# A change to a kernel

A Trainium2 kernel in Tile for eight cores. Each change is traced through the code before it is run; then its result is given, and at the end why.

## The inputs

From the reference program:

~~~python
D_MODEL = 2048
BATCH = 1
SEQ = 512
DEPTH = 1
MEM_LEN = 256
HEAD_DIM = 128
MOBA_HEADS = 8
MOBA_BLOCK = 256
MOBA_TOPK = 3
MOBA_Q_CHUNK = 16
DIL_CONFIGS = ((128, 1), (512, 4), (2048, 16))
DIL_HEADS_PER_GROUP = 4
MEM_HEADS = 4
MEM_HEAD_DIM = 256
ROPE_THETA = 10000.0
RMS_EPS = 1e-6
NEG = -1e30
N_BRANCH = 3
W_A = MOBA_HEADS * HEAD_DIM
W_B_QKV = len(DIL_CONFIGS) * DIL_HEADS_PER_GROUP * HEAD_DIM
W_B_OUT = DIL_HEADS_PER_GROUP * HEAD_DIM
W_M = MEM_HEADS * MEM_HEAD_DIM
IN_SPLITS = (W_A, W_A, W_A, W_A, W_B_QKV, W_B_QKV, W_B_QKV, W_B_OUT, W_M, W_M, N_BRANCH * D_MODEL)
IN_WIDTH = sum(IN_SPLITS)
kernel_name = "hybrid_moba_dilated_memory_gated"
_drawn_inputs = setup_float32
def setup_float32(seed: int = 0) -> dict:
    key = jax.random.key(0)
    ks = jax.random.split(key, 11)
    f32 = jnp.float32
    x = jax.random.normal(ks[0], (BATCH, SEQ, D_MODEL), f32)
    mem = jax.random.normal(ks[1], (BATCH, MEM_LEN, D_MODEL), f32)
    norm_in_g = 1.0 + 0.05 * jax.random.normal(ks[2], (DEPTH, D_MODEL), f32)
    norm_mem_g = 1.0 + 0.05 * jax.random.normal(ks[3], (D_MODEL,), f32)
    w_in = jax.random.normal(ks[4], (DEPTH, D_MODEL, IN_WIDTH), f32) * D_MODEL ** -0.5
    w_mem_kv = jax.random.normal(ks[5], (DEPTH, D_MODEL, 2 * W_M), f32) * D_MODEL ** -0.5
    w_proj_a = jax.random.normal(ks[6], (DEPTH, W_A, D_MODEL), f32) * W_A ** -0.5
    w_proj_b = jax.random.normal(ks[7], (DEPTH, W_B_OUT, D_MODEL), f32) * W_B_OUT ** -0.5
    w_proj_m = jax.random.normal(ks[8], (DEPTH, W_M, D_MODEL), f32) * W_M ** -0.5
    w_out = jax.random.normal(ks[9], (DEPTH, D_MODEL, D_MODEL), f32) * D_MODEL ** -0.5
    norm_final_g = 1.0 + 0.05 * jax.random.normal(ks[10], (D_MODEL,), f32)
    return {"x": x, "mem": mem, "norm_in_g": norm_in_g, "norm_mem_g": norm_mem_g,
            "w_in": w_in, "w_mem_kv": w_mem_kv, "w_proj_a": w_proj_a, "w_proj_b": w_proj_b,
            "w_proj_m": w_proj_m, "w_out": w_out, "norm_final_g": norm_final_g}
def setup_float32(seed=0):
    import zlib
    import numpy as np
    out = dict(_drawn_inputs(seed))
    spreads = {}
    factors = {'norm_in_g': 7.58, 'norm_mem_g': 8.0}
    for name, (base, spread) in spreads.items():
        noise = np.random.default_rng([zlib.crc32(name.encode()), seed]).standard_normal(out[name].shape)
        drawn = base * np.exp(spread * noise) if base else spread * noise
        out[name] = __import__('jax').numpy.asarray(drawn.astype(out[name].dtype))
    for name, factor in factors.items():
        out[name] = (out[name] * factor).astype(out[name].dtype)
    return out
def setup_inputs():
    return {k: jnp.asarray(v).astype(jnp.bfloat16) for k, v in setup_float32(0).items()}
~~~

## The kernel

This version passes the check below.

~~~python
import numpy as np
import ml_dtypes
from concourse import bass, mybir
from concourse.libnrt import PhysicalAddress, get_dma_mask_from_physical, logical_to_physical_core_id
BF, F16, F32 = mybir.dt.bfloat16, mybir.dt.float16, mybir.dt.float32
AF = mybir.ActivationFunctionType
OP = mybir.AluOpType
AX = mybir.AxisListType
ALL8 = ("core_a", "core_b", "hbm")
P = 128
NK = 16
D = 2048
EPS = 1e-6
NEG = -1e30
QA, KA, VA, ZA, QB, KB, VB, ZB, QM, ZM, GT = (
    0, 1024, 2048, 3072, 4096, 5632, 7168, 8704, 9216, 10240, 11264)
def input_shard_spec():
    return {
        "w_proj_a": (None, None, ALL8),
        "w_proj_b": (None, None, ALL8),
        "w_proj_m": (None, None, ALL8),
        "w_out": (None, None, ALL8),
        "w_mem_kv": (None, None, ALL8),
        "mem": (None, ALL8, None),
        "norm_final_g": (ALL8,),
    }
def _tables():
    pos = np.arange(512)
    seq = 2 * (pos % 256) + pos // 256
    half = 64
    inv = (np.float32(10000.0) ** (-np.arange(half, dtype=np.float32) / np.float32(half))).astype(np.float32)
    ang = (seq.astype(np.float32)[:, None] * inv[None, :]).astype(np.float32)
    cos = np.cos(ang).astype(np.float32).T
    sin = np.sin(ang).astype(np.float32).T
    rope = np.concatenate([np.concatenate([cos, cos], 0), np.concatenate([sin, sin], 0)], 1)
    perm = np.zeros((P, P), np.float32)
    for m in range(64):
        perm[m + 64, m] = -1.0
        perm[m, m + 64] = 1.0
    ident = np.eye(P, dtype=np.float32)
    s_q = seq.reshape(4, P)
    mask_a = np.zeros((P, 4, 512), np.float32)
    for qt in range(4):
        mask_a[:, qt, :] = np.where(seq[None, :] <= s_q[qt][:, None], 0.0, NEG)
    mask_b = np.zeros((2, P, 1536), np.float32)
    for par in range(2):
        own = 2 * np.arange(256) + par
        for t in range(2):
            sq = own[t * P:(t + 1) * P][:, None]
            allk = seq if t else np.concatenate([seq[0:128], seq[256:384]])
            ownk = own[: (t + 1) * P]
            parts = []
            for keys, win, dil in ((allk, 128, 1), (ownk, 512, 4), (ownk, 2048, 16)):
                dl = sq - keys[None, :]
                parts.append(np.where((dl >= 0) & (dl % dil == 0) & (dl <= win), 0.0, NEG))
            full = np.concatenate(parts, 1)
            if t == 0:
                mask_b[par, :, 0:512] = full
            else:
                mask_b[par, :, 512:1536] = full
    bf = ml_dtypes.bfloat16
    return (rope.astype(np.float16), perm.astype(np.float16), ident,
            mask_a.reshape(P, 2048).astype(bf), mask_b.reshape(2 * P, 1536).astype(bf))
def kernel(tc, ins, outs):
    nc = tc.nc
    out = outs[0][0]
    x, mem, w = ins["x"][0], ins["mem"][0], ins["w_in"][0]
    rope_np, perm_np, ident_np, mask_a_np, mask_b_np = _tables()
    rope_d = nc.inline_tensor(rope_np, name="rope_tab")
    perm_d = nc.inline_tensor(perm_np, name="perm_tab")
    ma_d = nc.inline_tensor(mask_a_np, name="mask_a_tab")
    mb_d = nc.inline_tensor(mask_b_np, name="mask_b_tab")
    pid = nc.sync.partition_id()
    vpid = nc.vector.partition_id()
    vpar, vpair = vpid % 2, vpid // 2
    par = pid % 2
    pair = pid // 2
    c128 = lambda base: bass.ds(base + pid * P, P)
    h128 = lambda base: bass.ds(base + pair * P, P)
    groups = [list(range(8))]
    RW = 272
    with (
        tc.sbuf_pool(name="one", bufs=1) as one,
        tc.sbuf_pool(name="wp", bufs=8) as wpool,
        tc.sbuf_pool(name="wk", bufs=2) as wk,
        tc.psum_pool(name="ps", bufs=1) as ps,
    ):
        def acc(n=512):
            return ps.tile([P, n], F32, name="acc", tag="acc", bufs=6)
        def tp(shape, dt):
            return ps.tile(shape, dt, name="tp", tag="tp", bufs=2)
        xv = x.rearrange("(ih p two) d -> p two ih d", two=2, p=P)
        xr = x.rearrange("(i two) (h n) -> two h i n", two=2, h=2)
        wv = w.rearrange("(k p) c -> p k c", p=P)
        wg = one.tile([P, NK, 2, 256], BF, name="wg", tag="wg")
        def load_wg(k0):
            for k in (k0, k0 + 8):
                for i, br in ((0, 0), (1, 2)):
                    nc.sync.dma_start(out=wg[:, k:k + 4, i], in_=wv[:, k:k + 4, bass.ds(GT + br * D + pid * 256, 256)])
        def load_w(src, sl, wide=False):
            n = 256 if wide else P
            t = wpool.tile([P, NK, n], BF, name="w2" if wide else "w", tag="w2" if wide else "w", bufs=2 if wide else 7)
            nc.sync.dma_start(out=t[:], in_=src[:, :, sl])
            return t
        def load_at(dst, sl):
            nc.sync.dma_start(out=dst, in_=wv[:, :, sl])
            return dst
        engines = mybir.EngineType
        front = tc.manual_schedule(engines={engines.PE, engines.DVE, engines.Activation, engines.Pool, engines.SP})
        front.__enter__()
        fr = one.tile([P, 4096], BF, name="fr", tag="ms")
        xt, mt = fr[:, 0:1024], fr[:, 1024:1536]
        gmat = one.tile([32, P], BF, name="gmat")
        nc.scalar.dma_start(out=mt, in_=mem.rearrange("r (q c) -> (r q) c", q=4))
        for h in range(2):
            nc.sync.dma_start(out=xt[h * 64:(h + 1) * 64, :],
                              in_=xr[bass.ds(pid // 4, 1), h, bass.ds((pid % 4) * 64, 64), :].rearrange("o i n -> (o i) n"))
        epst = one.tile([P, 1], F32, name="epst")
        nc.gpsimd.memset(epst[:], EPS)
        warm0 = one.tile([P, 1], F32, name="warm0")
        nc.scalar.activation(out=warm0[:], in_=epst[:], func=AF.Sqrt)
        nc.scalar.dma_start(out=gmat[0:16, :], in_=ins["norm_in_g"][0].rearrange("(k p) -> k p", p=P))
        nc.scalar.dma_start(out=gmat[16:32, :], in_=ins["norm_mem_g"][:].rearrange("(k p) -> k p", p=P))
        load_wg(0)
        onh = one.tile([P, 512], F16, name="onh")
        nc.gpsimd.memset(onh[:], 1.0)
        idh = one.tile([P, P], F16, name="idh")
        nc.gpsimd.affine_select(out=idh[:], in_=onh[:, 0:P], pattern=[[1, P]], compare_op=OP.is_equal, fill=0.0,
                                base=0, channel_multiplier=-1)
        sum2 = one.tile([P, 2, 64], F32, name="sum2")
        sum4 = one.tile([P, 32, 4], F32, name="sum4")
        hT = one.tile([P, 4, 8, 256], F16, name="hT", tag="hT")
        mT = one.tile([P, 8, 512], F16, name="mT", tag="mT")
        hO = one.tile([P, 4, 4, 256], F16, name="hO")
        mkva = one.tile([P, 8, 512], F16, name="mkva")
        kv0a = one.tile([P, 8, 512], F16, name="kv0a", tag="kv0a")
        ks = [2 * c + a + 8 * h for c in range(4) for a in range(2) for h in range(2)]
        slot = lambda k: ((k % 8) // 2, (k % 2) * 2 + k // 8)
        def hk(k, r0=0, r1=8):
            c, f = slot(k)
            return hT[:, c, r0:r1, f * 64:(f + 1) * 64]
        def hok(k):
            c, f = slot(k)
            return hO[:, c, f, :]
        def mhk(k):
            o = (k % 4) * 4 + k // 4
            return mT[:, :, o * 32:(o + 1) * 32]
        early = tc.collective(replica_groups=groups, shared_outs=[hT[:], mT[:], kv0a[:], mkva[:]], sems=7, stream="early")
        cc = early.__enter__()
        rouse = acc()
        def warm_pe(n):
            for _ in range(n):
                nc.tensor.matmul(rouse[:], lhsT=onh[:, 0:P], rhs=onh[:], start=True, stop=True)
        warm_pe(3)
        gcol = one.tile([P, 32], F32, name="gcol")
        for b in range(2):
            nc.vector.tensor_tensor(out=sum2[:, b, :], in0=idh[:, 0:64], in1=idh[:, 64:128], op=OP.add)
        nc.gpsimd.memset(sum4[:], 1.0)
        nc.gpsimd.affine_select(out=sum4[:], in_=sum4[:], pattern=[[-4, 32], [0, 4]], compare_op=OP.is_ge, fill=0.0,
                                base=0, channel_multiplier=1)
        nc.gpsimd.affine_select(out=sum4[:], in_=sum4[:], pattern=[[4, 32], [0, 4]], compare_op=OP.is_ge, fill=0.0,
                                base=3, channel_multiplier=-1)
        ss = one.tile([P, 4], F32, name="ss")
        xn16, mn16 = xt.bitcast(F16), mt.bitcast(F16)
        xsend, msend = fr[:, 2048:3072].bitcast(F16), fr[:, 3072:3584].bitcast(F16)
        def sq(src, o, eng):
            junk = wk.tile([P, 512], BF, name="junk", tag="pj")
            n = src.shape[1]
            if eng is nc.scalar:
                nc.scalar.activation(out=junk[:, 0:n], in_=src, func=AF.Square, accum_out=ss[:, o:o + 1])
            else:
                nc.vector.tensor_tensor_reduce(out=junk[:, 0:n], in0=src, in1=src, scale=1.0, scalar=0.0,
                                               op0=OP.mult, op1=OP.add, accum_out=ss[:, o:o + 1])
        def rstd_of(m, o):
            t_ps = tp([P, 1], F32)
            for i in range(2):
                nc.tensor.matmul(t_ps[:], lhsT=m[:].rearrange("p b j -> p (b j)"), rhs=ss[:, o + i:o + i + 1],
                                 start=(i == 0), stop=(i == 1))
            v = wk.tile([P, 1], F32, name="rsv", tag="rsv")
            nc.scalar.activation(out=v[:], in_=t_ps[:], func=AF.Sqrt, bias=epst[:], scale=1.0 / D)
            r = wk.tile([P, 1], F32, name="rsr", tag="rsr")
            nc.vector.reciprocal(out=r[:], in_=v[:])
            return r
        def scale_rows(dst, src, r):
            nc.vector.tensor_scalar(out=dst, in0=src, scalar1=r[:], scalar2=None, op0=OP.mult)
        nc.vector.memset(ss[:], 0.0)
        sq(mt, 2, nc.scalar)
        rmem = rstd_of(sum4, 2)
        gps = tp([P, 32], F32)
        nc.tensor.matmul(gps[:], lhsT=gmat[:], rhs=idh[0:32, 0:32], start=True, stop=True)
        scale_rows(mn16, mt, rmem)
        sq(xt[:, 0:512], 0, nc.scalar)
        sq(xt[:, 512:1024], 1, nc.vector)
        rx = rstd_of(sum2, 0)
        nc.scalar.copy(out=gcol[:], in_=gps[:])
        x_ps = [tp([P, 2, P], F16), tp([P, 2, P], F16)] + [acc()[:].bitcast(F16)[:, 0:256].rearrange("p (a q) -> p a q", a=2) for _ in range(2)]
        m_ps = acc()[:].bitcast(F16)[:, 0:512].rearrange("p (b q) -> p b q", b=4)
        gx = gcol[:, 0:16].rearrange("p (h c a) -> p c a h", h=2, c=4)
        gm = gcol[:, 16:32].rearrange("p (q b) -> p b q", q=4)
        for c in range(4):
            sl = slice(c * 256, (c + 1) * 256)
            scale_rows(xn16[:, sl], xt[:, sl], rx)
        for c in range(4):
            for a in range(2):
                lo = c * 256 + a * P
                nc.tensor.transpose(x_ps[c][:, a, :], xn16[:, lo:lo + P], idh[:])
        for b in range(4):
            nc.tensor.transpose(m_ps[:, b, :], mn16[:, b * P:(b + 1) * P], idh[:])
        for c in range(4):
            dst = xsend[:, c * 256:(c + 1) * 256]
            nc.vector.tensor_tensor(out=dst.rearrange("p (a h j) -> p a h j", a=2, h=2),
                                           in0=x_ps[c][:].rearrange("p a (h j) -> p a h j", h=2),
                                           in1=gx[:, c].unsqueeze(3).broadcast_to([P, 2, 2, 64]), op=OP.mult)
            inc = cc.remote_dma_broadcast_einops(hT[:, c], dst, remote_sem=cc.sems[c], repeat="R p f -> S p R f")
        nc.gpsimd.memset(wg[:, 4, 0, 0:1], 0.0)
        load_wg(4)
        nc.vector.tensor_tensor(out=msend.rearrange("p (b q j) -> p b q j", b=4, q=4),
                                in0=m_ps.rearrange("p b (j q) -> p b q j", q=4),
                                in1=gm.unsqueeze(3).broadcast_to([P, 4, 4, 32]), op=OP.mult)
        inc = cc.remote_dma_broadcast_einops(mT[:], msend, remote_sem=cc.sems[4], repeat="R p f -> S p R f")
        ropeo = one.tile([P, 512], F16, name="ropeo")
        nc.gpsimd.memset(ropeo[:, 0:1], 0.0)
        for c in range(4):
            cc.wait_inc(cc.sems[c], inc, acquire=[hT[:, c]])
        cc.wait_inc(cc.sems[4], inc, acquire=[mT[:]])
        kvv = ins["w_mem_kv"][0].rearrange("(k p) c -> p k c", p=P)
        for i in range(2):
            nc.sync.dma_start(out=ropeo[:, i * 256:(i + 1) * 256],
                              in_=rope_d[:, bass.ds(i * 512 + par * 256, 256)])
        perm = one.tile([P, P], F16, name="perm")
        nc.sync.dma_start(out=perm[:], in_=perm_d[:, :])
        w_kb0 = load_w(wv, h128(KB))
        w_vb0 = load_w(wv, h128(VB))
        w_mkv = load_w(kvv, slice(0, 256), True)
        wx = one.tile([P, NK, 512], BF, name="wx", tag="xs")
        w_ka = load_at(wx[:, :, 0:128], c128(KA))
        rope_t = one.tile([P, 1024], F16, name="rope", tag="u10")
        nc.sync.dma_start(out=rope_t[:], in_=rope_d[:, :])
        w_qa = load_at(wx[:, :, 128:256], c128(QA))
        maska = one.tile([P, 4, 512], BF, name="maska", tag="u11")
        nc.sync.dma_start(out=maska[:], in_=ma_d[:, :].rearrange("p (q s) -> p q s", q=4))
        w_va = load_at(wx[:, :, 256:384], c128(VA))
        w_za = load_at(wx[:, :, 384:512], c128(ZA))
        w_kb1 = load_w(wv, h128(KB + 512))
        w_kb2 = load_w(wv, h128(KB + 1024))
        w_vb1 = load_w(wv, h128(VB + 512))
        w_vb2 = load_w(wv, h128(VB + 1024))
        w_qb = [load_w(wv, h128(QB + g * 512)) for g in range(3)]
        w_qm = load_w(wv, bass.ds(QM + pair * 256, 256), True)
        w_zb = load_w(wv, h128(ZB))
        w_zm = load_w(wv, bass.ds(ZM + pair * 256, 256), True)
        maskb = one.tile([P, 1536], BF, name="maskb")
        nc.sync.dma_start(out=maskb[:], in_=mb_d[bass.ds(par * P, P), :])
        wlate = one.tile([P, 32, 256], BF, name="wlate", tag="wg")
        wpa, wpm, wo = wlate[:, 0:8], wlate[:, 8:16], wlate[:, 16:32]
        wpb = one.tile([P, 4, 256], BF, name="wpb")
        for dst, nm in ((wpm, "w_proj_m"), (wpa, "w_proj_a"), (wpb[:], "w_proj_b")):
            nc.sync.dma_start(out=dst, in_=ins[nm][0].rearrange("(k p) c -> p k c", p=P))
        wgb = load_w(wv, bass.ds(GT + D + pid * 256, 256), True)
        nc.sync.dma_start(out=wo, in_=ins["w_out"][0].rearrange("(k p) c -> p k c", p=P))
        gf = one.tile([P, 256], BF, name="gf")
        nc.sync.dma_start(out=gf[:], in_=ins["norm_final_g"][:].unsqueeze(0).broadcast_to([P, 256]))
        xres = one.tile([P, 4, 256], BF, name="xres")
        for pr in range(2):
            nc.sync.dma_start(out=xres[:, 2 * pr:2 * pr + 2, :], in_=xv[:, pr, :, bass.ds(pid * 256, 256)])
        warm_pe(5)
        gacc = [acc() for _ in range(4)]
        for k in ks:
            c, f = slot(k)
            for i in range(2):
                for dt in range(2):
                    nc.tensor.matmul(gacc[i * 2 + dt][:].rearrange("p (r j) -> p r j", r=8),
                                     lhsT=wg[:, k, i, dt * P:(dt + 1) * P], rhs=hk(k),
                                     start=(k == ks[0]), stop=(k == ks[-1]))
        front.__exit__(None, None, None)
        for c in range(4):
            nc.vector.tensor_copy(out=hO[:, c].rearrange("p f (r j) -> p r f j", r=4),
                                  in_=hT[:, c, bass.ds(vpar * 4, 4), :].rearrange("p r (f j) -> p r f j", f=4))
        tgt = one.tile([P, 3, 2, 512], F16, name="tgt")
        for j in range(4):
            nc.scalar.activation(out=tgt[:, 2 * (j // 2), j % 2, :], in_=gacc[j][:], func=AF.Tanh, scale=0.5)
        def proj(wt, rhs, n):
            a = acc()
            for k in ks:
                r = rhs(k)
                o = a[:, 0:n]
                if len(r.shape) == 3:
                    o = o.rearrange("p (r j) -> p r j", r=r.shape[1])
                nc.tensor.matmul(o, lhsT=wt[:, k, :], rhs=r, start=(k == ks[0]), stop=(k == ks[-1]))
            return a
        def proj_v(wts, lhs, ts):
            a = acc()
            n = len(wts) * P
            for i, t in enumerate(ts):
                for j, wt in enumerate(wts):
                    o = i * n + j * P
                    for k in ks:
                        nc.tensor.matmul(a[:, o:o + P], lhsT=lhs(k, t), rhs=wt[:, k, :],
                                         start=(k == ks[0]), stop=(k == ks[-1]))
            return a
        def roped(a, n, cs, sn, dst):
            q16 = wk.tile([P, n], F16, name="q16", tag="q16")
            nc.scalar.copy(out=q16[:], in_=a[:, 0:n])
            rot = tp([P, n], F32)
            nc.tensor.matmul(rot[:], lhsT=perm[:], rhs=q16[:], start=True, stop=True)
            t1 = wk.tile([P, n], F16, name="t1", tag="t1")
            nc.vector.tensor_tensor(out=t1[:], in0=q16[:], in1=cs, op=OP.mult)
            t2 = wk.tile([P, n], F16, name="t2", tag="t2")
            nc.vector.tensor_tensor(out=t2[:], in0=rot[:], in1=sn, op=OP.mult)
            return nc.vector.tensor_tensor(out=dst, in0=t1[:], in1=t2[:], op=OP.add)
        def silu2(a, n, dst):
            t = wk.tile([P, n], F16, name="zt", tag="zt")
            nc.scalar.activation(out=t[:], in_=a[:, 0:n], func=AF.Tanh, scale=0.5)
            nc.vector.scalar_tensor_tensor(out=dst, in0=t[:], scalar=1.0, in1=a[:, 0:n], op0=OP.add, op1=OP.mult)
        def softmax(sm, n, mx, sc, tag="pj"):
            nb = wk.tile([P, 1], F32, name="nb", tag="nb", bufs=4)
            nc.vector.tensor_scalar(out=nb[:], in0=mx, scalar1=-sc, scalar2=None, op0=OP.mult)
            pr = wk.tile([P, n], F16, name="pr", tag=tag)
            l = wk.tile([P, 1], F32, name="l", tag="l", bufs=4)
            nc.scalar.activation(out=pr[:], in_=sm, func=AF.Exp, bias=nb[:], scale=sc, accum_out=l[:])
            rl = wk.tile([P, 1], F32, name="rl", tag="rl", bufs=4)
            nc.vector.reciprocal(out=rl[:], in_=l[:])
            nc.vector.tensor_scalar(out=pr[:], in0=pr[:], scalar1=rl[:], scalar2=None, op0=OP.mult)
            return pr
        def masked(sm, a, mask, mx):
            nc.vector.tensor_tensor_reduce(out=sm, in0=a, in1=mask, scale=1.0, scalar=-3e38,
                                           op0=OP.add, op1=OP.max, accum_out=mx)
        def transposed(pr, nblk, dst=None):
            if dst is None:
                pt = wk.tile([P, nblk, P], F16, name="pt", tag="pt")
                dst = pt[:]
            for g in range(0, nblk, 4):
                m = min(4, nblk - g)
                t_ps = tp([P, m, P], F16)
                for b in range(m):
                    nc.tensor.transpose(t_ps[:, b, :], pr[:, (g + b) * P:(g + b + 1) * P], idh[:])
                nc.vector.tensor_copy(out=dst[:, g:g + m, :], in_=t_ps[:])
            return dst
        sc = float(P) ** -0.5
        cosf, sinf = rope_t[:, 0:512], rope_t[:, 512:1024]
        coso, sino = ropeo[:, 0:256], ropeo[:, 256:512]
        ho_t = lambda k, t: hok(k)[:, t * P:(t + 1) * P]
        skv0 = one.tile([P, 512], F16, name="skv0", tag="skv0")
        roped(proj(w_kb0, hok, 256), 256, coso, sino, skv0[:, 0:256])
        nc.scalar.copy(out=skv0[:, 256:512], in_=proj_v([w_vb0], ho_t, (0, 1))[:, 0:256])
        inc = cc.remote_dma_broadcast_einops(kv0a[:], skv0[:], remote_sem=cc.sems[5], repeat="R p c -> S p R c")
        cc.wait_inc(cc.sems[5], inc, acquire=[kv0a[:]])
        smkv = one.tile([P, 512], F16, name="smkv", tag="smkv")
        for et in range(2):
            nc.scalar.copy(out=smkv[:, et * 256:(et + 1) * 256], in_=proj(w_mkv[:, :, et * P:(et + 1) * P], mhk, 256)[:, 0:256])
        inc = cc.remote_dma_broadcast_einops(mkva[:], smkv[:], remote_sem=cc.sems[6], repeat="R p c -> S p R c")
        cc.wait_inc(cc.sems[6], inc, acquire=[mkva[:]])
        early.__exit__(None, None, None)
        zmt = one.tile([P, 2, 256], F32, name="zmt", tag="u00")
        yM = one.tile([P, 8, 2, 256], BF, name="yM", tag="mT")
        yB = one.tile([P, 8, 256], BF, name="yB")
        kv0 = one.tile([P, 2, 512], F16, name="kv0")
        yA = one.tile([P, 8, 512], BF, name="yA", tag="ms")
        with tc.collective(replica_groups=groups, shared_outs=[yM[:], yB[:], yA[:]], sems=3, stream="mid") as cc:
            def gather(i, dst, src, pat):
                inc = cc.remote_dma_broadcast_einops(dst, src, remote_sem=cc.sems[i], repeat=pat)
                cc.wait_inc(cc.sems[i], inc, acquire=[dst])
            ka = one.tile([P, 512], F16, name="ka")
            roped(proj(w_ka, hk, 512), 512, cosf, sinf, ka[:])
            qa = one.tile([P, 512], F16, name="qa")
            roped(proj(w_qa, hk, 512), 512, cosf, sinf, qa[:])
            va = one.tile([P, 4, P], F16, name="va")
            vaT = wk.tile([P, 512], F16, name="vaT", tag="q16")
            nc.scalar.copy(out=vaT[:], in_=proj(w_va, hk, 512)[:])
            va_ps = tp([P, 4, P], F16)
            for t in range(4):
                nc.tensor.transpose(va_ps[:, t, :], vaT[:, t * P:(t + 1) * P], idh[:])
            nc.scalar.copy(out=va[:], in_=va_ps[:])
            zat = one.tile([P, 512], F32, name="zat", tag="u01")
            yacc = acc()
            def a_scores(qt):
                full = qt % 2 == 1
                n = 512 if full else 256
                a = acc()
                if full:
                    rhs, mk_ = ka[:], maska[:, qt, :]
                else:
                    rhs = ka[:].rearrange("p (r i) -> p r i", r=2)[:, :, 0:P]
                    mk_ = maska[:, qt, :].rearrange("p (r i) -> p r i", r=2)[:, :, 0:P]
                av = a[:, 0:n] if full else a[:, 0:n].rearrange("p (r i) -> p r i", r=2)
                nc.tensor.matmul(av, lhsT=qa[:, qt * P:(qt + 1) * P], rhs=rhs, start=True, stop=True)
                sm = wk.tile([P, n], F32, name="sm", tag="sm")
                mx = wk.tile([P, 1], F32, name="mx", tag="mx", bufs=4)
                masked(sm[:] if full else sm[:].rearrange("p (r i) -> p r i", r=2), av, mk_, mx[:])
                return softmax(sm[:], n, mx[:], sc)
            def a_out(qt, pr):
                tiles = [0, 1, 2, 3] if qt % 2 else [0, 2]
                pt = transposed(pr, len(tiles))
                for b, vt in enumerate(tiles):
                    nc.tensor.matmul(yacc[:, qt * P:(qt + 1) * P], lhsT=va[:, vt, :], rhs=pt[:, b, :],
                                     start=(b == 0), stop=(b == len(tiles) - 1))
            prs = [a_scores(0), a_scores(1)]
            silu2(proj(w_za, hk, 512), 512, zat[:])
            a_out(0, prs[0])
            prs.append(a_scores(2))
            a_out(1, prs[1])
            prs.append(a_scores(3))
            kb1 = one.tile([P, 256], F16, name="kb1")
            roped(proj(w_kb1, hok, 256), 256, coso, sino, kb1[:])
            a_out(2, prs[2])
            kb2 = one.tile([P, 256], F16, name="kb2")
            roped(proj(w_kb2, hok, 256), 256, coso, sino, kb2[:])
            a_out(3, prs[3])
            ya = one.tile([P, 512], BF, name="ya")
            nc.vector.tensor_tensor(out=ya[:], in0=yacc[:], in1=zat[:], op=OP.mult)
            gather(1, yA[:], ya[:], "R p q -> S p R q")
            vg = one.tile([P, 2, 256], F16, name="vg")
            nc.scalar.copy(out=vg[:].rearrange("p t c -> p (t c)"), in_=proj_v([w_vb1, w_vb2], ho_t, (0, 1))[:])
            qb = [one.tile([P, 256], F16, name=f"qb{g}") for g in range(3)]
            for g in range(3):
                after = roped(proj(w_qb[g], hok, 256), 256, coso, sino, qb[g][:])
            qmT = one.tile([P, 2, 256], F16, name="qmT")
            for et in range(2):
                nc.scalar.copy(out=qmT[:, et, :], in_=proj(w_qm[:, :, et * P:(et + 1) * P], hok, 256)[:, 0:256])
            with tc.issue_after(after.ins):
                mk = one.tile([P, 2, 256], F16, name="mk", tag="skv0")
                nc.vector.tensor_copy(out=mk[:].rearrange("p e m -> p (e m)"), in_=mkva[:, bass.ds(vpair, 1), :].rearrange("p o c -> p (o c)"))
                mvt = one.tile([P, 2, 256], F16, name="mvt", tag="smkv")
                nc.vector.tensor_copy(out=mvt[:].rearrange("p e m -> p (e m)"), in_=mkva[:, bass.ds(vpair + 4, 1), :].rearrange("p o c -> p (o c)"))
                nc.vector.tensor_copy(out=kv0[:], in_=kv0a[:, bass.ds(vpair * 2, 2), :])
            mv_ps = tp([P, 2, 2, P], F16)
            for mt in range(2):
                for et in range(2):
                    nc.tensor.transpose(mv_ps[:, mt, et, :], mvt[:, et, mt * P:(mt + 1) * P], idh[:])
            mv = one.tile([P, 2, 256], F16, name="mv")
            nc.vector.tensor_copy(out=mv[:].rearrange("p t c -> p (t c)"), in_=mv_ps[:].rearrange("p t e c -> p (t e c)"))
            s_m = []
            for t in range(2):
                a = acc()
                for et in range(2):
                    nc.tensor.matmul(a[:, 0:256], lhsT=qmT[:, et, t * P:(t + 1) * P], rhs=mk[:, et, :],
                                     start=(et == 0), stop=(et == 1))
                s_m.append(a)
            ptm = one.tile([P, 2, 2, P], F16, name="ptm")
            pr_m = []
            for t in range(2):
                mx = wk.tile([P, 1], F32, name="mx", tag="mx", bufs=4)
                nc.vector.tensor_reduce(out=mx[:], in_=s_m[t][:, 0:256], axis=AX.X, op=OP.max)
                pr_m.append(softmax(s_m[t][:, 0:256], 256, mx[:], 1.0 / 16.0, "prm"))
            kb0 = kv0[:, :, 0:256]
            vb0 = lambda r, ih: kv0[:, r, 256 + ih * P:256 + (ih + 1) * P]
            s0 = acc()
            nc.tensor.matmul(s0[:, 0:256].rearrange("p (r i) -> p r i", r=2), lhsT=qb[0][:, 0:P],
                             rhs=kb0[:, :, 0:P], start=True, stop=True)
            nc.tensor.matmul(s0[:, 256:384], lhsT=qb[1][:, 0:P], rhs=kb1[:, 0:P], start=True, stop=True)
            nc.tensor.matmul(s0[:, 384:512], lhsT=qb[2][:, 0:P], rhs=kb2[:, 0:P], start=True, stop=True)
            s1a, s1b = acc(), acc()
            nc.tensor.matmul(s1a[:].rearrange("p (r i) -> p r i", r=2), lhsT=qb[0][:, P:256], rhs=kb0, start=True, stop=True)
            nc.tensor.matmul(s1b[:, 0:256], lhsT=qb[1][:, P:256], rhs=kb1[:], start=True, stop=True)
            nc.tensor.matmul(s1b[:, 256:512], lhsT=qb[2][:, P:256], rhs=kb2[:], start=True, stop=True)
            sm0 = wk.tile([P, 512], F32, name="sm0", tag="sm")
            mx0 = wk.tile([P, 1], F32, name="mx", tag="mx", bufs=4)
            masked(sm0[:], s0[:], maskb[:, 0:512], mx0[:])
            pr0 = softmax(sm0[:], 512, mx0[:], sc)
            sm1 = wpool.tile([P, 1024], F32, name="sm1", tag="w", bufs=7)
            m2 = wk.tile([P, 2], F32, name="m2", tag="m2")
            masked(sm1[:, 0:512], s1a[:], maskb[:, 512:1024], m2[:, 0:1])
            masked(sm1[:, 512:1024], s1b[:], maskb[:, 1024:1536], m2[:, 1:2])
            mx1 = wk.tile([P, 1], F32, name="mx", tag="mx", bufs=4)
            nc.vector.tensor_tensor(out=mx1[:], in0=m2[:, 0:1], in1=m2[:, 1:2], op=OP.max)
            pr1 = softmax(sm1[:], 1024, mx1[:], sc)
            for et in range(2):
                silu2(proj(w_zm[:, :, et * P:(et + 1) * P], hok, 256), 256, zmt[:, et, :])
            for t in range(2):
                transposed(pr_m[t], 2, ptm[:, :, t, :])
            ym = one.tile([P, 2, 256], BF, name="ym")
            for et in range(2):
                a = acc()
                for mt in range(2):
                    nc.tensor.matmul(a[:, 0:256], lhsT=mv[:, mt, et * P:(et + 1) * P],
                                     rhs=ptm[:, mt, :, :].rearrange("p t q -> p (t q)"), start=(mt == 0), stop=(mt == 1))
                nc.vector.tensor_tensor(out=ym[:, et, :], in0=a[:, 0:256], in1=zmt[:, et, :], op=OP.mult)
            gather(0, yM[:], ym[:], "R p e q -> S p R e q")
            zbt = one.tile([P, 256], F32, name="zbt")
            silu2(proj(w_zb, hok, 256), 256, zbt[:])
            yb_ps = acc()
            def b_out(t, pr):
                if t == 0:
                    vts = [vb0(0, 0), vb0(1, 0), vg[:, 0, 0:P], vg[:, 0, P:]]
                else:
                    vts = [vb0(r, ih) for r in range(2) for ih in range(2)]
                    vts += [vg[:, 0, 0:P], vg[:, 1, 0:P], vg[:, 0, P:], vg[:, 1, P:]]
                pt = transposed(pr, len(vts))
                for b, vt in enumerate(vts):
                    nc.tensor.matmul(yb_ps[:, t * P:(t + 1) * P], lhsT=vt, rhs=pt[:, b, :],
                                     start=(b == 0), stop=(b == len(vts) - 1))
            def proj_am(hf, dt):
                a = acc()
                dsl = slice(dt * P, (dt + 1) * P)
                for j in range(8):
                    nc.tensor.matmul(a[:, 256:512], lhsT=wpm[:, j, dsl], rhs=yM[:, (j // 2) * 2 + hf, j % 2, :],
                                     start=(j == 0), stop=(j == 7))
                for j in range(8):
                    nc.tensor.matmul(a[:, 0:256], lhsT=wpa[:, j, dsl], rhs=yA[:, j, hf * 256:(hf + 1) * 256],
                                     start=(j == 0), stop=(j == 7))
                u = one.tile([P, 2, 256], F32, name=f"u{hf}{dt}", tag=f"u{hf}{dt}")
                for br, o in ((0, 0), (2, 1)):
                    nc.vector.scalar_tensor_tensor(out=u[:, o, :], in0=tgt[:, br, dt, hf * 256:(hf + 1) * 256], scalar=1.0,
                                                   in1=a[:, o * 256:(o + 1) * 256], op0=OP.add, op1=OP.mult)
                nc.vector.tensor_tensor(out=u[:, 0, :], in0=u[:, 0, :], in1=u[:, 1, :], op=OP.add)
                return u
            def gate_b(dt):
                a = proj(wgb[:, :, dt * P:(dt + 1) * P], hk, 512)
                return nc.scalar.activation(out=tgt[:, 1, dt, :], in_=a[:], func=AF.Tanh, scale=0.5)
            gate_b(0)
            b_out(0, pr0)
            b_out(1, pr1)
            yb = one.tile([P, 256], BF, name="yb")
            nc.vector.tensor_tensor(out=yb[:], in0=yb_ps[:, 0:256], in1=zbt[:], op=OP.mult)
            late = tc.manual_schedule(engines={mybir.EngineType.Pool})
            late.__enter__()
            gather(2, yB[:], yb[:], "R p q -> S p R q")
        def to_rank0(cc, sem, done, rcv):
            for arm in tc.SwitchCoreId([mybir.EngineType.Pool]):
                rank = arm.logical % 8
                chip = [logical_to_physical_core_id(arm.logical - rank + r, arm.node_id_4) for r in range(8)]
                masks = [get_dma_mask_from_physical(c, chip[0]) for c in chip]
                pa0 = PhysicalAddress.from_phys(chip[0], node_id=arm.node_id_4)
                if rank:
                    cc.remote_dma(rcv[:, rank, :], rcv[:, 0, :], remote_sem=sem, pid=pa0.pnc, routing_id=pa0.rid,
                                  dma_engine_mask=masks[rank], local_sem=done)
                    cc.wait_inc(done, bin(masks[rank]).count("1"), acquire_for_writing=[rcv[:, 0, :]], block_collective=True)
                else:
                    cc.wait_inc(sem, sum(bin(m).count("1") for m in masks[1:]), acquire=[rcv])
        ov = out.rearrange("(ih p two) d -> two ih p d", two=2, p=P)
        with tc.issue_after(gate_b(1).ins):
            warm = wk.tile([P, 1], F32, name="warm", tag="sf")
            nc.scalar.activation(out=warm[:], in_=epst[:], func=AF.Sqrt)
        mallt = one.tile([P, 4, 8, 256], BF, name="mallt", tag="xs")
        rcvt = one.tile([P, 4, 8, RW // 2], F32, name="rcvt", tag="hT")
        nc.gpsimd.memset(rcvt[:], 0.0)
        with tc.collective(replica_groups=groups, shared_outs=[mallt[:], rcvt[:]], sems=12, stream="late") as cc:
            for hf in range(2):
                us = [proj_am(hf, dt) for dt in range(2)]
                mg = wk.tile([P, 2, 2, P], BF, name="mg", tag="mg")
                for dt in range(2):
                    a = acc()
                    for j in range(4):
                        nc.tensor.matmul(a[:, 0:256], lhsT=wpb[:, j, dt * P:(dt + 1) * P],
                                         rhs=yB[:, 2 * j + hf, :], start=(j == 0), stop=(j == 3))
                    tb = wk.tile([P, 256], F32, name="tb", tag="q16")
                    nc.vector.scalar_tensor_tensor(out=tb[:], in0=tgt[:, 1, dt, hf * 256:(hf + 1) * 256], scalar=1.0,
                                                   in1=a[:, 0:256], op0=OP.add, op1=OP.mult)
                    nc.vector.tensor_tensor(out=mg[:, :, dt, :], in0=us[dt][:, 0, :].rearrange("p (t q) -> p t q", t=2),
                                            in1=tb[:].rearrange("p (t q) -> p t q", t=2), op=OP.add)
                for ih in range(2):
                    t = 2 * hf + ih
                    gather(4 + t, mallt[:, t], mg[:, ih].rearrange("p d q -> p (d q)"), "R p q -> S p R q")
            late2 = tc.manual_schedule(engines={mybir.EngineType.DVE, mybir.EngineType.Activation})
            late2.__enter__()
            def x_new(t):
                a = acc()
                for j in range(8):
                    for dt in range(2):
                        nc.tensor.matmul(a[:, 0:256], lhsT=mallt[:, t, j, dt * P:(dt + 1) * P], rhs=wo[:, 2 * j + dt, :],
                                         start=(dt == 0 and j == 0), stop=(dt == 1 and j == 7))
                xn = wk.tile([P, 256], F32, name="xn", tag="t1")
                nc.vector.scalar_tensor_tensor(out=xn[:], in0=a[:, 0:256], scalar=0.25, in1=xres[:, t, :], op0=OP.mult, op1=OP.add)
                snd = rcvt[:, t, 0, :]
                junk2 = wk.tile([P, 256], BF, name="junk2", tag="zt")
                nc.scalar.activation(out=junk2[:], in_=xn[:], func=AF.Square, accum_out=snd[:, 128:129])
                nc.vector.tensor_tensor(out=snd[:, 0:128].bitcast(BF), in0=xn[:], in1=gf[:], op=OP.mult)
                to_rank0(cc, cc.sems[t], cc.sems[8 + t], rcvt[:, t])
            def finish(t):
                rcv = rcvt[:, t]
                ssf = wk.tile([P, 1], F32, name="ssf", tag="ssf")
                nc.vector.tensor_reduce(out=ssf[:], in_=rcv[:, :, 128:129].rearrange("p r o -> p (r o)"), axis=AX.X, op=OP.add)
                sf = wk.tile([P, 1], F32, name="sf", tag="sf")
                nc.scalar.activation(out=sf[:], in_=ssf[:], func=AF.Sqrt, bias=epst[:], scale=1.0 / D)
                rf = wk.tile([P, 1], F32, name="rf", tag="rf")
                nc.vector.reciprocal(out=rf[:], in_=sf[:])
                ot = wpool.tile([P, 8, 256], BF, name="ot", tag="w", bufs=7)
                step = 8 if t < 3 else 4
                for lo in range(0, 8, step):
                    hi = lo + step
                    nc.vector.tensor_scalar(out=ot[:, lo:hi], in0=rcv[:, lo:hi, 0:128].bitcast(BF), scalar1=rf[:],
                                            scalar2=None, op0=OP.mult)
                    with tc.If(pid == 0):
                        nc.sync.dma_start(out=ov[t // 2, t % 2, :, lo * 256:hi * 256],
                                          in_=ot[:, lo:hi].rearrange("p r c -> p (r c)"))
            for t in range(3):
                x_new(t)
            finish(0)
            x_new(3)
            for t in range(1, 4):
                finish(t)
            late2.__exit__(None, None, None)
        late.__exit__(None, None, None)
~~~

## The check

Each version is built for the chip and then run in the instruction-level simulator with its race detector on. The run must end, and the outputs must be finite and agree with the reference within bounds. A version can fail by a data race, a semaphore race, a deadlock, NaN or inf, wrong values, a read of memory that it has not written, or a refusal by the build. The simulator fills memory that was never written with NaN and refuses most reads of bytes that still belong to an earlier tile. Tile gives a tile its slot at its first write; tiles of one tag take their slots in the order in which the code first writes them, while other ready work may be reordered; a deadlock over slots is found when the kernel is built.

## Change 1, to the kernel above

~~~diff
--- before.py
+++ after.py
@@ -22,6 +22,7 @@
         "w_out": (None, None, ALL8),
         "w_mem_kv": (None, None, ALL8),
         "mem": (None, ALL8, None),
+        "x": (None, ALL8, None),
         "norm_final_g": (ALL8,),
     }
 def _tables():
@@ -70,13 +71,6 @@
     perm_d = nc.inline_tensor(perm_np, name="perm_tab")
     ma_d = nc.inline_tensor(mask_a_np, name="mask_a_tab")
     mb_d = nc.inline_tensor(mask_b_np, name="mask_b_tab")
-    pid = nc.sync.partition_id()
-    vpid = nc.vector.partition_id()
-    vpar, vpair = vpid % 2, vpid // 2
-    par = pid % 2
-    pair = pid // 2
-    c128 = lambda base: bass.ds(base + pid * P, P)
-    h128 = lambda base: bass.ds(base + pair * P, P)
     groups = [list(range(8))]
     RW = 272
     with (
@@ -89,8 +83,20 @@
             return ps.tile([P, n], F32, name="acc", tag="acc", bufs=6)
         def tp(shape, dt):
             return ps.tile(shape, dt, name="tp", tag="tp", bufs=2)
-        xv = x.rearrange("(ih p two) d -> p two ih d", two=2, p=P)
-        xr = x.rearrange("(i two) (h n) -> two h i n", two=2, h=2)
+        engines = mybir.EngineType
+        front = tc.manual_schedule(engines={engines.PE, engines.DVE, engines.Activation, engines.Pool, engines.SP})
+        front.__enter__()
+        fr = one.tile([P, 4096], BF, name="fr", tag="ms")
+        xt, mt = fr[:, 0:1024], fr[:, 1024:1536]
+        nc.sync.dma_start(out=xt, in_=x.rearrange("j (h n) -> (j h) n", h=2))
+        nc.scalar.dma_start(out=mt, in_=mem.rearrange("r (q c) -> (r q) c", q=4))
+        pid = nc.sync.partition_id()
+        vpid = nc.vector.partition_id()
+        vpar, vpair = vpid % 2, vpid // 2
+        par = pid % 2
+        pair = pid // 2
+        c128 = lambda base: bass.ds(base + pid * P, P)
+        h128 = lambda base: bass.ds(base + pair * P, P)
         wv = w.rearrange("(k p) c -> p k c", p=P)
         wg = one.tile([P, NK, 2, 256], BF, name="wg", tag="wg")
         def load_wg(k0):
@@ -105,16 +111,7 @@
         def load_at(dst, sl):
             nc.sync.dma_start(out=dst, in_=wv[:, :, sl])
             return dst
-        engines = mybir.EngineType
-        front = tc.manual_schedule(engines={engines.PE, engines.DVE, engines.Activation, engines.Pool, engines.SP})
-        front.__enter__()
-        fr = one.tile([P, 4096], BF, name="fr", tag="ms")
-        xt, mt = fr[:, 0:1024], fr[:, 1024:1536]
         gmat = one.tile([32, P], BF, name="gmat")
-        nc.scalar.dma_start(out=mt, in_=mem.rearrange("r (q c) -> (r q) c", q=4))
-        for h in range(2):
-            nc.sync.dma_start(out=xt[h * 64:(h + 1) * 64, :],
-                              in_=xr[bass.ds(pid // 4, 1), h, bass.ds((pid % 4) * 64, 64), :].rearrange("o i n -> (o i) n"))
         epst = one.tile([P, 1], F32, name="epst")
         nc.gpsimd.memset(epst[:], EPS)
         warm0 = one.tile([P, 1], F32, name="warm0")
@@ -127,7 +124,7 @@
         idh = one.tile([P, P], F16, name="idh")
         nc.gpsimd.affine_select(out=idh[:], in_=onh[:, 0:P], pattern=[[1, P]], compare_op=OP.is_equal, fill=0.0,
                                 base=0, channel_multiplier=-1)
-        sum2 = one.tile([P, 2, 64], F32, name="sum2")
+        sum2 = one.tile([P, 64, 2], F32, name="sum2")
         sum4 = one.tile([P, 32, 4], F32, name="sum4")
         hT = one.tile([P, 4, 8, 256], F16, name="hT", tag="hT")
         mT = one.tile([P, 8, 512], F16, name="mT", tag="mT")
@@ -136,16 +133,17 @@
         kv0a = one.tile([P, 8, 512], F16, name="kv0a", tag="kv0a")
         ks = [2 * c + a + 8 * h for c in range(4) for a in range(2) for h in range(2)]
         slot = lambda k: ((k % 8) // 2, (k % 2) * 2 + k // 8)
-        def hk(k, r0=0, r1=8):
+        def hk(k):
             c, f = slot(k)
-            return hT[:, c, r0:r1, f * 64:(f + 1) * 64]
+            return hT[:, c].rearrange("p r (f w i) -> p f w r i", f=4, w=2)[:, f]
         def hok(k):
             c, f = slot(k)
             return hO[:, c, f, :]
         def mhk(k):
             o = (k % 4) * 4 + k // 4
             return mT[:, :, o * 32:(o + 1) * 32]
-        early = tc.collective(replica_groups=groups, shared_outs=[hT[:], mT[:], kv0a[:], mkva[:]], sems=7, stream="early")
+        xcol = nc.dram_tensor("xcol", [8, 64, 256], BF)
+        early = tc.collective(replica_groups=groups, shared_outs=[hT[:], mT[:], kv0a[:], mkva[:], xcol[:, :, :]], sems=8, stream="early")
         cc = early.__enter__()
         rouse = acc()
         def warm_pe(n):
@@ -153,13 +151,12 @@
                 nc.tensor.matmul(rouse[:], lhsT=onh[:, 0:P], rhs=onh[:], start=True, stop=True)
         warm_pe(3)
         gcol = one.tile([P, 32], F32, name="gcol")
-        for b in range(2):
-            nc.vector.tensor_tensor(out=sum2[:, b, :], in0=idh[:, 0:64], in1=idh[:, 64:128], op=OP.add)
-        nc.gpsimd.memset(sum4[:], 1.0)
-        nc.gpsimd.affine_select(out=sum4[:], in_=sum4[:], pattern=[[-4, 32], [0, 4]], compare_op=OP.is_ge, fill=0.0,
-                                base=0, channel_multiplier=1)
-        nc.gpsimd.affine_select(out=sum4[:], in_=sum4[:], pattern=[[4, 32], [0, 4]], compare_op=OP.is_ge, fill=0.0,
-                                base=3, channel_multiplier=-1)
+        for m, n in ((sum2, 2), (sum4, 4)):
+            nc.gpsimd.memset(m[:], 1.0)
+            nc.gpsimd.affine_select(out=m[:], in_=m[:], pattern=[[-n, P // n], [0, n]], compare_op=OP.is_ge, fill=0.0,
+                                    base=0, channel_multiplier=1)
+            nc.gpsimd.affine_select(out=m[:], in_=m[:], pattern=[[n, P // n], [0, n]], compare_op=OP.is_ge, fill=0.0,
+                                    base=n - 1, channel_multiplier=-1)
         ss = one.tile([P, 4], F32, name="ss")
         xn16, mn16 = xt.bitcast(F16), mt.bitcast(F16)
         xsend, msend = fr[:, 2048:3072].bitcast(F16), fr[:, 3072:3584].bitcast(F16)
@@ -172,7 +169,7 @@
                 nc.vector.tensor_tensor_reduce(out=junk[:, 0:n], in0=src, in1=src, scale=1.0, scalar=0.0,
                                                op0=OP.mult, op1=OP.add, accum_out=ss[:, o:o + 1])
         def rstd_of(m, o):
-            t_ps = tp([P, 1], F32)
+            t_ps = acc(1)
             for i in range(2):
                 nc.tensor.matmul(t_ps[:], lhsT=m[:].rearrange("p b j -> p (b j)"), rhs=ss[:, o + i:o + i + 1],
                                  start=(i == 0), stop=(i == 1))
@@ -184,14 +181,12 @@
         def scale_rows(dst, src, r):
             nc.vector.tensor_scalar(out=dst, in0=src, scalar1=r[:], scalar2=None, op0=OP.mult)
         nc.vector.memset(ss[:], 0.0)
-        sq(mt, 2, nc.scalar)
-        rmem = rstd_of(sum4, 2)
-        gps = tp([P, 32], F32)
-        nc.tensor.matmul(gps[:], lhsT=gmat[:], rhs=idh[0:32, 0:32], start=True, stop=True)
-        scale_rows(mn16, mt, rmem)
         sq(xt[:, 0:512], 0, nc.scalar)
         sq(xt[:, 512:1024], 1, nc.vector)
         rx = rstd_of(sum2, 0)
+        sq(mt, 2, nc.scalar)
+        gps = acc(32)
+        nc.tensor.matmul(gps[:], lhsT=gmat[:], rhs=idh[0:32, 0:32], start=True, stop=True)
         nc.scalar.copy(out=gcol[:], in_=gps[:])
         x_ps = [tp([P, 2, P], F16), tp([P, 2, P], F16)] + [acc()[:].bitcast(F16)[:, 0:256].rearrange("p (a q) -> p a q", a=2) for _ in range(2)]
         m_ps = acc()[:].bitcast(F16)[:, 0:512].rearrange("p (b q) -> p b q", b=4)
@@ -204,16 +199,19 @@
             for a in range(2):
                 lo = c * 256 + a * P
                 nc.tensor.transpose(x_ps[c][:, a, :], xn16[:, lo:lo + P], idh[:])
-        for b in range(4):
-            nc.tensor.transpose(m_ps[:, b, :], mn16[:, b * P:(b + 1) * P], idh[:])
+        rmem = rstd_of(sum4, 2)
         for c in range(4):
             dst = xsend[:, c * 256:(c + 1) * 256]
-            nc.vector.tensor_tensor(out=dst.rearrange("p (a h j) -> p a h j", a=2, h=2),
-                                           in0=x_ps[c][:].rearrange("p a (h j) -> p a h j", h=2),
-                                           in1=gx[:, c].unsqueeze(3).broadcast_to([P, 2, 2, 64]), op=OP.mult)
+            for h in range(2):
+                nc.vector.tensor_tensor(out=dst.rearrange("p (a h w i) -> p h a w i", a=2, h=2, w=2)[:, h],
+                                        in0=x_ps[c][:].rearrange("p a (i w h) -> p h a w i", w=2, h=2)[:, h],
+                                        in1=gx[:, c, :, h].unsqueeze(2).unsqueeze(3).broadcast_to([P, 2, 2, 32]), op=OP.mult)
             inc = cc.remote_dma_broadcast_einops(hT[:, c], dst, remote_sem=cc.sems[c], repeat="R p f -> S p R f")
         nc.gpsimd.memset(wg[:, 4, 0, 0:1], 0.0)
         load_wg(4)
+        scale_rows(mn16, mt, rmem)
+        for b in range(4):
+            nc.tensor.transpose(m_ps[:, b, :], mn16[:, b * P:(b + 1) * P], idh[:])
         nc.vector.tensor_tensor(out=msend.rearrange("p (b q j) -> p b q j", b=4, q=4),
                                 in0=m_ps.rearrange("p b (j q) -> p b q j", q=4),
                                 in1=gm.unsqueeze(3).broadcast_to([P, 4, 4, 32]), op=OP.mult)
@@ -260,22 +258,20 @@
         nc.sync.dma_start(out=wo, in_=ins["w_out"][0].rearrange("(k p) c -> p k c", p=P))
         gf = one.tile([P, 256], BF, name="gf")
         nc.sync.dma_start(out=gf[:], in_=ins["norm_final_g"][:].unsqueeze(0).broadcast_to([P, 256]))
-        xres = one.tile([P, 4, 256], BF, name="xres")
-        for pr in range(2):
-            nc.sync.dma_start(out=xres[:, 2 * pr:2 * pr + 2, :], in_=xv[:, pr, :, bass.ds(pid * 256, 256)])
         warm_pe(5)
         gacc = [acc() for _ in range(4)]
         for k in ks:
             c, f = slot(k)
             for i in range(2):
                 for dt in range(2):
-                    nc.tensor.matmul(gacc[i * 2 + dt][:].rearrange("p (r j) -> p r j", r=8),
+                    nc.tensor.matmul(gacc[i * 2 + dt][:].rearrange("p (w r i) -> p w r i", w=2, r=8),
                                      lhsT=wg[:, k, i, dt * P:(dt + 1) * P], rhs=hk(k),
                                      start=(k == ks[0]), stop=(k == ks[-1]))
         front.__exit__(None, None, None)
         for c in range(4):
-            nc.vector.tensor_copy(out=hO[:, c].rearrange("p f (r j) -> p r f j", r=4),
-                                  in_=hT[:, c, bass.ds(vpar * 4, 4), :].rearrange("p r (f j) -> p r f j", f=4))
+            nc.vector.tensor_copy(out=hO[:, c].rearrange("p f (r i) -> p f r i", r=8),
+                                  in_=hT[:, c].rearrange("p r (f w i) -> p f r w i", f=4, w=2)[:, :, :, bass.ds(vpar, 1), :]
+                                  .rearrange("p f r w i -> p f r (w i)"))
         tgt = one.tile([P, 3, 2, 512], F16, name="tgt")
         for j in range(4):
             nc.scalar.activation(out=tgt[:, 2 * (j // 2), j % 2, :], in_=gacc[j][:], func=AF.Tanh, scale=0.5)
@@ -286,6 +282,8 @@
                 o = a[:, 0:n]
                 if len(r.shape) == 3:
                     o = o.rearrange("p (r j) -> p r j", r=r.shape[1])
+                if len(r.shape) == 4:
+                    o = o.rearrange("p (w r i) -> p w r i", w=2, r=8)
                 nc.tensor.matmul(o, lhsT=wt[:, k, :], rhs=r, start=(k == ks[0]), stop=(k == ks[-1]))
             return a
         def proj_v(wts, lhs, ts):
@@ -340,6 +338,10 @@
         cosf, sinf = rope_t[:, 0:512], rope_t[:, 512:1024]
         coso, sino = ropeo[:, 0:256], ropeo[:, 256:512]
         ho_t = lambda k, t: hok(k)[:, t * P:(t + 1) * P]
+        xrow = wpool.tile([64, 8, 256], BF, name="xrow", tag="w", bufs=7)
+        nc.sync.dma_start(out=xrow[:], in_=x.rearrange("j (s c) -> j s c", s=8))
+        inc = cc.remote_dma_broadcast_einops(xcol[:, :, :], xrow[:], remote_sem=cc.sems[7], rearrange="R p S c -> S R p c")
+        cc.wait_inc(cc.sems[7], inc, acquire=[xcol[:, :, :]])
         skv0 = one.tile([P, 512], F16, name="skv0", tag="skv0")
         roped(proj(w_kb0, hok, 256), 256, coso, sino, skv0[:, 0:256])
         nc.scalar.copy(out=skv0[:, 256:512], in_=proj_v([w_vb0], ho_t, (0, 1))[:, 0:256])
@@ -351,6 +353,10 @@
         inc = cc.remote_dma_broadcast_einops(mkva[:], smkv[:], remote_sem=cc.sems[6], repeat="R p c -> S p R c")
         cc.wait_inc(cc.sems[6], inc, acquire=[mkva[:]])
         early.__exit__(None, None, None)
+        xres = one.tile([P, 4, 256], BF, name="xres")
+        xv = xcol.rearrange("r (i two) c -> (r i) two c", two=2).rearrange("(ih p) two c -> p two ih c", p=P)
+        for pr in range(2):
+            nc.sync.dma_start(out=xres[:, 2 * pr:2 * pr + 2, :], in_=xv[:, pr])
         zmt = one.tile([P, 2, 256], F32, name="zmt", tag="u00")
         yM = one.tile([P, 8, 2, 256], BF, name="yM", tag="mT")
         yB = one.tile([P, 8, 256], BF, name="yB")
~~~

### Trace

1. The hunks, in order.
- `input_shard_spec`: `x` is sharded by rows, so each core holds [64, 2048].
- `pid`, `vpid` and the lambdas move inside `front`, after the new `xt` load and the `mt` load. The old `xv`, `xr` and the two half loads go.
- `sum2` becomes [P, 64, 2] and is built on Pool with `sum4`.
- `hk` returns a 4-D view; DRAM tensor `xcol` [8, 64, 256] joins `shared_outs`; `sems` goes from 7 to 8.
- `rstd_of` and `gps` move from tag `tp` to tag `acc`; the mem work moves behind x.
- The `xsend` write is split per `h`, with a new token order.
- `gacc`, `hO` and `proj` follow the new order.
- `xrow` (tag `w`) is loaded and exchanged into `xcol`; `xres` is read from `xcol` after the early exit.

2. Row load and norm. `x.rearrange("j (h n) -> (j h) n", h=2)` puts row j, half h on partition 2j+h: 128 partitions of 1024. Does `sum2` pair the right partitions? With n=2 the selects keep p-2b >= 0 and 1+2b-p >= 0, hence b = p//2. Partition 0 pairs with 1, 64 with 65, 126 with 127. The two matmuls add `ss` columns 0 and 1, which gives the whole row's sum. `sum4` gets the same bounds as before. Closed.

3. `acc` slots, six banks. First writes run: `rouse`, rx `t_ps`, `gps`, `x_ps[2]`, `x_ps[3]`, rmem `t_ps`, `m_ps`, then four `gacc`. Is the seventh write, `m_ps`, stuck, since `rouse` lives until `warm_pe(5)`? By then the rx `t_ps` was read by the `Sqrt` and `gps` by the copy into `gcol`; both precede the rmem `Sqrt` on ScalarE. Slots come from a free pool, so `m_ps` takes one of those two and need not have `rouse`'s. The four `gacc` find the other, plus those of `x_ps[2]`, `x_ps[3]` and rmem `t_ps`. `x_ps[0]` and `x_ps[1]` hold both `tp` slots alone.

4. The front's engine orders, manual. ScalarE: square x, `Sqrt` rx, square mem, copy `gcol`, `Sqrt` rmem. TensorE: rx sums, `gps`, eight transposes, rmem sums, mem transposes. VectorE: `memset(ss)`, square x, reciprocal rx, four scales, reciprocal rmem, eight multiplies, `mn16` scale, `msend`. Can VectorE's reciprocal of rmem wait on something behind it? It needs the rmem `Sqrt`, which needs TensorE after the transposes, which need only the four earlier scales. No cycle. `junk` has two buffers for three squares; the third needs a free one, and the first is already finished on the same ScalarE order.

5. `xsend`. In the transpose, column q = 2j+h with j = 2i+w, so `"p a (i w h) -> p h a w i"` is right: q=0 is i=0,w=0,h=0; q=127 is i=31,w=1,h=1. The output chunk is (a h w i), 2*2*2*32 = 256. The gain `gx[:, c, :, h]` is [P, 2] and broadcasts to [P, 2, 2, 32]; its feature block h*8+2c+a agrees with `slot`, f = a*2+h. For k=0, c=0,f=0; for k=9, c=0,f=3; for k=15, c=3,f=3. One PSUM input and one SBUF input is a legal pair: the Trainium skill's PSUM page allows one PSUM tensor input to VectorE and element-aligned reads.

6. Token order. `hk` gives [P, 2, 8, 32] ordered w, r, i. Position w*256+r*32+i holds row 64r+2i+w, which equals 2*(pos%256)+pos//256. Position 0 is row 0, 255 is row 510, 256 is row 1, 511 is row 511, as in `_tables`. `gacc` and `proj` use the same (w r i) output view with 512 columns, one bank. Three free dims fit the 4-D operand layout. The `hO` copy takes w = `vpar`, [P, 4, 8, 1, 32] folded to [P, 4, 8, 32], and position r*32+i is own row 2*(pos)+par. All `hk` callers go through `proj` or `gacc`; `hok` stays 2-D.

7. `xrow` in tag `w`, seven slots. Order: kb0, vb0, kb1, kb2, vb1, vb2, qb0, qb1, qb2, zb, then `xrow` eleventh. Four releases are needed: for instance kb0, vb0, kb1 go to qb1, qb2, zb, and kb2 to `xrow`. But kb1 and kb2 are consumed in the `mid` block, textually after `xrow`'s exchange and its Pool wait. Is this a circle? `proj(w_kb2...)` needs `hO`, the loaded weight, `acc` slots and `roped`'s buffers. The work before it (`ka`, `qa`, `va`, scores, `za`, kb1) reads `hT`, `rope_t`, `maska`; none of it reads `kv0a`, `mkva` or `xcol`, and none runs on Pool. So kb2 is freed without Pool.

8. SP order could be stricter: `xrow`'s load may stand after every front load, including `wgb`, which in tag `w2` (two buffers: mkv, qm, zm, wgb) may have to wait for the `w_qm` projection. That projection needs `hO`, the qb weights' predecessors and `acc`; the consumers of `mkva` and `kv0a` (`mk`, `mvt`, `kv0`) come after it in code. `yacc` is freed by `ya`, a VectorE multiply, not by the gather. Still no circle. Could the early exit hold back all engines? `w_zb`'s load is already a front SP instruction that depends on kb1, projected in `mid`; an all-engine stop at the early exit would lock the passing kernel. Closed.

9. After `xrow`: `sm1` is twelfth, and vb1's release by `vg` precedes it; the four `ot` tiles follow vb2 and the qb weights. Bytes per slot: 16*128*2 = 4096, and `xrow` is 8*256*2 = 4096 on 64 partitions. No growth.

10. `xcol`. Sender R delivers its [64, 256] slice S to core S at `xcol[R]`; all eight R fill the tensor. The read of `xres` follows `cc.wait_inc(cc.sems[7], inc, acquire=[xcol[:, :, :]])`; semaphore index 7 fits `sems=8` and is used once. Row 64r+2i+two becomes `(r i) two`, stride of r = 16384 = 32*512, so the merge holds, and pair index ih*128+p equals row//2, as the old `xv`. Columns are pid*256 onward, consistent with `gf` and `w_out` shards. The Trainium skill's hang page counts a remote DMA into HBM as an ordinary remote write; no crossbar transpose is in flight beside it.

11. Moved registers. `pid` is read first in `load_wg(0)`, `vpar` in the `hO` copy; both are set before. The two loads issued ahead need no `pid`.

12. Weighing: no certain fault was met. The riskiest new access is `xrow`'s slot and the `xcol` exchange that waits on it; it is closed by the kb2 and `w_qm` projections not needing Pool. What stays open is whether the builder accepts a plain DRAM tensor as a shared output, and the unprinted inside of `remote_dma_broadcast_einops` with `rearrange`. The forecast is that the version passes.

Verdict before the run: it passes the check (chance of passing: 77 in 100).

### Result

The version passed the check.

## Why change 1 passed

A near version deadlocked:

~~~text
concourse.bass_interp.DeadlockException: Deadlock detected!
Tile tp_187 (needed by I-188, InstMatmult from kernel.py::174) is waiting for a slot of tag 'tp' (without tag= or offset=, a tile's tag is its name) of pool 'ps' (bufs=2); all of that tag's slots are held by tp_170, tp_171.
If the tiles on a line above must be live at the same time, raise bufs= for their tag or give some of them another tag.
Core 0, ins I-189, InstMatmult from kernel.py::174 deadlocked waiting for instruction I-188, InstMatmult from kernel.py::174 to start in instruction I-189
[cut]
~~~

From that version to this one:

~~~diff
--- before.py
+++ after.py
@@ -170,5 +170,5 @@
                                                op0=OP.mult, op1=OP.add, accum_out=ss[:, o:o + 1])
         def rstd_of(m, o):
-            t_ps = tp([P, 1], F32)
+            t_ps = acc(1)
             for i in range(2):
                 nc.tensor.matmul(t_ps[:], lhsT=m[:].rearrange("p b j -> p (b j)"), rhs=ss[:, o + i:o + i + 1],
@@ -186,5 +186,5 @@
         rx = rstd_of(sum2, 0)
         sq(mt, 2, nc.scalar)
-        gps = tp([P, 32], F32)
+        gps = acc(32)
         nc.tensor.matmul(gps[:], lhsT=gmat[:], rhs=idh[0:32, 0:32], start=True, stop=True)
         nc.scalar.copy(out=gcol[:], in_=gps[:])
~~~

The riskiest place is the memory norm moved behind the x transposes. Inside the manually ordered `front`, `rmem = rstd_of(sum4, 2)` now stands between those transposes and the multiplies that read them. `x_ps[0]` and `x_ps[1]` then hold both `tp` slots until the multiplies finish. VectorE reaches the multiplies only after `nc.vector.reciprocal(out=r[:], in_=v[:])` for rmem.

The line that keeps this right is `t_ps = acc(1)`. In `acc` (six buffers) the first writes run: `rouse`, rx `t_ps`, `gps`, `x_ps[2]`, `x_ps[3]`, rmem `t_ps`. The last is sixth of six, so it needs no release.

The near version wrote `t_ps = tp([P, 1], F32)`. Its message says `tp_187`, needed by matmul I-188, waits while `tp_170` and `tp_171` hold the tag. By the hunk header, line 174 is the matmul in `rstd_of`; rx's tile is the first of the tag and cannot wait, so `tp_187` is rmem's tile. The transposes stand before it on TensorE, so the holders are `x_ps[0]` and `x_ps[1]`. The circle: matmul waits for a slot, slot for the multiplies, multiplies for the reciprocal, reciprocal for `Sqrt`, `Sqrt` for the matmul.

In the kernel before the change, rmem was computed ahead of the transposes, so its slot was free again in time. The rule, that a tile waits for a free slot of its tag, is in the message; the order that closes the circle is in the code.

On a chip. No chip run of this version is shown, and a pass in the simulator leaves that open.

The trace in hindsight. Steps 3 and 4 decided it: the slot count, then VectorE's order. Step 4 says the transposes "need only the four earlier scales"; they also read `idh`, built on Pool, and need their PSUM slots, which here are free. Step 7's "its Pool wait" is false: the `cc.wait_inc` on `cc.sems[7]` lacks `block_collective=True`, so it holds no engine itself; later accesses to `xcol` wait. Step 10's "counts a remote DMA into HBM as an ordinary remote write" is false: the Trainium skill's hang page counts it as the semaphore write that ends it. Step 12's doubts, a DRAM tensor as shared output and the unprinted `rearrange` send, are settled for the checker by the pass. Step 8's remark on an all-engine stop at the early exit is inference.

To carry over. When work is moved within a manually ordered region, list for each tag which tiles are live at the moved tile's first write, and check whether their last readers stand on some engine behind the moved work's own result.
